# Expert weight streaming in the MoE phase: loads counted per expert, with the loader's, ScalarE's and index-table code adapted

A Trainium2 kernel in raw Bass, reviewed for correctness before it was run.

## The reference

~~~python
import jax
import jax.numpy as jnp
from jax import lax
import numpy as np
D_MODEL = 1024
BATCH = 1
SEQ = 256
DEPTH = 1
CHUNK = 64
HEAD_DIM = 64
N_RWKV_HEADS = 8
N_FOX_HEADS = 8
D_RWKV = N_RWKV_HEADS * HEAD_DIM
D_FOX = N_FOX_HEADS * HEAD_DIM
D_MIX = D_RWKV + D_FOX
DECAY_LORA = 64
AAA_LORA = 64
GATE_LORA = 128
R_OFF = 0
K_OFF = D_RWKV
V_OFF = 2 * D_RWKV
WD_OFF = 3 * D_RWKV
AD_OFF = WD_OFF + DECAY_LORA
GD_OFF = AD_OFF + AAA_LORA
RWKV_COLS = GD_OFF + GATE_LORA
FOX_COLS = 4 * D_FOX + N_FOX_HEADS
D_IN = RWKV_COLS + FOX_COLS
Q_BLOCK = 128
N_EXPERTS = 32
TOP_K = 4
D_EXPERT = D_MODEL
SWIGLU_ALPHA = 1.702
SWIGLU_LIMIT = 7.0
EXPERT_BLOCK = 256
NORM_EPS = 1e-6
GN_EPS = 64e-5
N_MOD = 6
kernel_name = 'hybrid_rwkv7_fox_moe_adaln_block'
def rms_norm(x, g):
    xf = x.astype(jnp.float32)
    y = xf * lax.rsqrt(jnp.mean(xf * xf, axis=-1, keepdims=True) + NORM_EPS)
    return (y * g.astype(jnp.float32)).astype(x.dtype)
def modulate(h, shift, scale):
    return h * (1 + scale[:, None, :]) + shift[:, None, :]
def rwkv7_mix(p, mu_shift, w0, w2, a0, a2, g2, k_k, k_a, r_k, gn_w, gn_b):
    B, S, _ = p.shape
    out_dtype = p.dtype
    pf = p.astype(jnp.float32)
    p_prev = jnp.pad(pf, ((0, 0), (1, 0), (0, 0)))[:, :-1]
    pf = pf + mu_shift * (p_prev - pf)
    r = pf[..., R_OFF:K_OFF]
    k = pf[..., K_OFF:V_OFF]
    v = pf[..., V_OFF:WD_OFF]
    wd = pf[..., WD_OFF:AD_OFF]
    ad = pf[..., AD_OFF:GD_OFF]
    gd = pf[..., GD_OFF:RWKV_COLS]
    w = -jax.nn.softplus(-(w0 + jnp.tanh(wd) @ w2)) - 0.5
    decay = jnp.exp(-jnp.exp(w))
    a = jax.nn.sigmoid(a0 + ad @ a2)
    g = jax.nn.sigmoid(gd) @ g2
    hs = lambda t: t.reshape(B, S, N_RWKV_HEADS, HEAD_DIM)
    kk = hs(k * k_k)
    kk = kk / jnp.maximum(jnp.sqrt(jnp.sum(kk * kk, axis=-1, keepdims=True)), 1e-12)
    k = k * (1 + (a - 1) * k_a)
    r_h, k_h, v_h, d_h, a_h = hs(r), hs(k), hs(v), hs(decay), hs(a)
    def step(state, inp):
        r_t, k_t, v_t, d_t, kk_t, a_t = inp
        sa = jnp.einsum('bhvk,bhk->bhv', state, -kk_t)
        state = (state * d_t[:, :, None, :]
                 + sa[..., None] * (kk_t * a_t)[:, :, None, :]
                 + v_t[..., None] * k_t[:, :, None, :])
        y_t = jnp.einsum('bhvk,bhk->bhv', state, r_t)
        return state, y_t
    xs = tuple(jnp.moveaxis(t, 1, 0) for t in (r_h, k_h, v_h, d_h, kk, a_h))
    s0 = jnp.zeros((B, N_RWKV_HEADS, HEAD_DIM, HEAD_DIM), jnp.float32)
    _, y = lax.scan(step, s0, xs)
    y = jnp.moveaxis(y, 0, 1)
    mean = jnp.mean(y, axis=-1, keepdims=True)
    var = jnp.mean(jnp.square(y - mean), axis=-1, keepdims=True)
    y = ((y - mean) * lax.rsqrt(var + GN_EPS)).reshape(B, S, D_RWKV) * gn_w + gn_b
    bonus = jnp.sum(r_h * k_h * r_k, axis=-1, keepdims=True) * v_h
    y = y + bonus.reshape(B, S, D_RWKV)
    return (y * g).astype(out_dtype)
def fox_mix(p, b_f, q_norm_g, k_norm_g, o_norm_g):
    B, S, _ = p.shape
    hs = lambda t: t.reshape(B, S, N_FOX_HEADS, HEAD_DIM)
    q = rms_norm(hs(p[..., 0:D_FOX]), q_norm_g)
    k = rms_norm(hs(p[..., D_FOX:2 * D_FOX]), k_norm_g)
    v = hs(p[..., 2 * D_FOX:3 * D_FOX])
    og = p[..., 3 * D_FOX:4 * D_FOX]
    log_f = jax.nn.log_sigmoid(p[..., 4 * D_FOX:].astype(jnp.float32) + b_f.astype(jnp.float32))
    cum = jnp.transpose(jnp.cumsum(log_f, axis=1), (0, 2, 1))
    q, k, v = (jnp.transpose(t, (0, 2, 1, 3)) for t in (q, k, v))
    scale = HEAD_DIM ** -0.5
    outs = []
    for blk in range(S // Q_BLOCK):
        q0 = blk * Q_BLOCK
        kv_len = q0 + Q_BLOCK
        qb = q[:, :, q0:kv_len]
        kb = k[:, :, :kv_len]
        vb = v[:, :, :kv_len]
        s = jnp.einsum('bhqd,bhkd->bhqk', qb, kb).astype(jnp.float32) * scale
        s = s + cum[:, :, q0:kv_len, None] - cum[:, :, None, :kv_len]
        mask = (q0 + jnp.arange(Q_BLOCK))[:, None] >= jnp.arange(kv_len)[None, :]
        s = jnp.where(mask, s, -jnp.inf)
        pr = jax.nn.softmax(s, axis=-1)
        outs.append(jnp.einsum('bhqk,bhkd->bhqd', pr.astype(vb.dtype), vb))
    o = jnp.transpose(jnp.concatenate(outs, axis=2), (0, 2, 1, 3))
    o = rms_norm(o, o_norm_g).reshape(B, S, D_FOX)
    return o * jax.nn.sigmoid(og)
def moe_ffn(h, w_router, b_router, w_gate_up, b_gate_up, w_down, b_down):
    B, S, D = h.shape
    T = B * S
    ht = h.reshape(T, D)
    logits = (ht @ w_router).astype(jnp.float32) + b_router.astype(jnp.float32)
    top_val, top_idx = lax.top_k(logits, TOP_K)
    gates = jax.nn.softmax(top_val, axis=-1)
    n_slots = T * TOP_K
    flat_e = top_idx.reshape(-1)
    flat_tok = jnp.arange(n_slots, dtype=jnp.int32) // TOP_K
    flat_gate = gates.reshape(-1)
    order = jnp.argsort(flat_e)
    sorted_e = flat_e[order]
    counts = jnp.zeros((N_EXPERTS,), jnp.int32).at[flat_e].add(1)
    starts = jnp.cumsum(counts) - counts
    padded = (counts + EXPERT_BLOCK - 1) // EXPERT_BLOCK * EXPERT_BLOCK
    pad_ends = jnp.cumsum(padded)
    pad_starts = pad_ends - padded
    dest = pad_starts[sorted_e] + (jnp.arange(n_slots, dtype=jnp.int32) - starts[sorted_e])
    n_blocks = -(-n_slots // EXPERT_BLOCK) + N_EXPERTS
    cap = n_blocks * EXPERT_BLOCK
    buf_tok = jnp.full((cap,), T, jnp.int32).at[dest].set(flat_tok[order])
    buf_gate = jnp.zeros((cap,), jnp.float32).at[dest].set(flat_gate[order])
    block_starts = jnp.arange(n_blocks, dtype=jnp.int32) * EXPERT_BLOCK
    block_e = jnp.minimum(jnp.searchsorted(pad_ends, block_starts, side='right'), N_EXPERTS - 1)
    h_pad = jnp.concatenate([ht, jnp.zeros((1, D), ht.dtype)], axis=0)
    xb = h_pad[buf_tok].reshape(n_blocks, EXPERT_BLOCK, D)
    def expert_block(args):
        xblk, e = args
        gu = xblk @ w_gate_up[e] + b_gate_up[e]
        gate = jnp.minimum(gu[:, :D_EXPERT], SWIGLU_LIMIT)
        up = jnp.clip(gu[:, D_EXPERT:], -SWIGLU_LIMIT, SWIGLU_LIMIT)
        act = gate * jax.nn.sigmoid(SWIGLU_ALPHA * gate) * (up + 1)
        return act @ w_down[e] + b_down[e]
    yb = lax.map(expert_block, (xb, block_e))
    y = yb.reshape(cap, D) * buf_gate[:, None].astype(yb.dtype)
    out = jax.ops.segment_sum(y, buf_tok, num_segments=T + 1)[:T]
    return out.reshape(B, S, D)
def setup_inputs(seed: int = 0):
    key = jax.random.key(seed)
    ks = jax.random.split(key, 32)
    f32 = jnp.float32
    L = DEPTH
    nrm = lambda k, shape, s: jax.random.normal(k, shape, f32) * s
    gain = lambda k, shape: 1.0 + 0.05 * jax.random.normal(k, shape, f32)
    return {
        'x': nrm(ks[0], (BATCH, SEQ, D_MODEL), 1.0),
        'c': nrm(ks[1], (BATCH, D_MODEL), 1.0),
        'w_ada': nrm(ks[2], (L, D_MODEL, N_MOD * D_MODEL), D_MODEL ** -0.5),
        'b_ada': nrm(ks[3], (L, N_MOD * D_MODEL), 0.02),
        'norm1_g': gain(ks[4], (L, D_MODEL)),
        'w_in': nrm(ks[5], (L, D_MODEL, D_IN), D_MODEL ** -0.5),
        'mu_shift': jax.random.uniform(ks[6], (L, RWKV_COLS), f32),
        'w0': jax.random.uniform(ks[7], (L, D_RWKV), f32, -6.0, -1.0),
        'w2': nrm(ks[8], (L, DECAY_LORA, D_RWKV), 0.5 * DECAY_LORA ** -0.5),
        'a0': nrm(ks[9], (L, D_RWKV), 0.5),
        'a2': nrm(ks[10], (L, AAA_LORA, D_RWKV), AAA_LORA ** -0.5),
        'g2': nrm(ks[11], (L, GATE_LORA, D_RWKV), GATE_LORA ** -0.5),
        'k_k': 0.85 + nrm(ks[12], (L, D_RWKV), 0.05),
        'k_a': gain(ks[13], (L, D_RWKV)),
        'r_k': nrm(ks[14], (L, N_RWKV_HEADS, HEAD_DIM), 0.1),
        'gn_w': gain(ks[15], (L, D_RWKV)),
        'gn_b': nrm(ks[16], (L, D_RWKV), 0.02),
        'b_f': jax.random.uniform(ks[17], (L, N_FOX_HEADS), f32, 1.0, 5.0),
        'q_norm_g': gain(ks[18], (L, HEAD_DIM)),
        'k_norm_g': gain(ks[19], (L, HEAD_DIM)),
        'o_norm_g': gain(ks[20], (L, HEAD_DIM)),
        'w_out': nrm(ks[21], (L, D_MIX, D_MODEL), D_MIX ** -0.5),
        'norm2_g': gain(ks[22], (L, D_MODEL)),
        'w_router': nrm(ks[23], (L, D_MODEL, N_EXPERTS), D_MODEL ** -0.5),
        'b_router': nrm(ks[24], (L, N_EXPERTS), 0.01),
        'w_gate_up': nrm(ks[25], (L, N_EXPERTS, D_MODEL, 2 * D_EXPERT), D_MODEL ** -0.5),
        'b_gate_up': nrm(ks[26], (L, N_EXPERTS, 2 * D_EXPERT), 0.02),
        'w_down': nrm(ks[27], (L, N_EXPERTS, D_EXPERT, D_MODEL), D_EXPERT ** -0.5),
        'b_down': nrm(ks[28], (L, N_EXPERTS, D_MODEL), 0.02),
        'final_g': gain(ks[29], (D_MODEL,)),
    }
def reference(x, c, w_ada, b_ada, norm1_g, w_in, mu_shift, w0, w2, a0, a2, g2, k_k, k_a,
              r_k, gn_w, gn_b, b_f, q_norm_g, k_norm_g, o_norm_g, w_out, norm2_g,
              w_router, b_router, w_gate_up, b_gate_up, w_down, b_down, final_g):
    c_act = jax.nn.silu(c)
    for l in range(DEPTH):
        mod = c_act @ w_ada[l] + b_ada[l]
        shift1, scale1, gate1, shift2, scale2, gate2 = jnp.split(mod, N_MOD, axis=-1)
        h = modulate(rms_norm(x, norm1_g[l]), shift1, scale1)
        p = h @ w_in[l]
        y_rwkv = rwkv7_mix(p[..., :RWKV_COLS], mu_shift[l], w0[l], w2[l], a0[l], a2[l], g2[l],
                           k_k[l], k_a[l], r_k[l], gn_w[l], gn_b[l])
        y_fox = fox_mix(p[..., RWKV_COLS:], b_f[l], q_norm_g[l], k_norm_g[l], o_norm_g[l])
        y = jnp.concatenate([y_rwkv, y_fox], axis=-1) @ w_out[l]
        x = x + gate1[:, None, :] * y
        h = modulate(rms_norm(x, norm2_g[l]), shift2, scale2)
        x = x + gate2[:, None, :] * moe_ffn(h, w_router[l], b_router[l], w_gate_up[l],
                                            b_gate_up[l], w_down[l], b_down[l])
    return rms_norm(x, final_g)
_drawn_inputs = setup_inputs
def setup_inputs(seed=0):
    import zlib
    import numpy as np
    out = dict(_drawn_inputs(seed))
    spreads = {}
    factors = {'gn_w': 2.972,
     'gn_b': 4.077,
     'q_norm_g': 4.365,
     'k_norm_g': 4.3,
     'b_router': 3.106,
     'b_gate_up': 6.822,
     'b_down': 8.0}
    for name, (base, spread) in spreads.items():
        noise = np.random.default_rng([zlib.crc32(name.encode()), seed]).standard_normal(out[name].shape)
        drawn = base * np.exp(spread * noise) if base else spread * noise
        out[name] = jnp.asarray(drawn.astype(out[name].dtype))
    for name, factor in factors.items():
        out[name] = (out[name] * factor).astype(out[name].dtype)
    return out
~~~

## The kernel before

This version passed the check below.

Parts that the change does not touch are left out, as marked.

~~~python
import concourse.bass as bass
from concourse import mybir
from contextlib import ExitStack
F32 = mybir.dt.float32
F32R = mybir.dt.float32r
I32 = mybir.dt.int32
I8 = mybir.dt.int8
U32 = mybir.dt.uint32
ALU = mybir.AluOpType
ACT = mybir.ActivationFunctionType
AX = mybir.AxisListType
P = 128
D = 1024
KT = D // P
T = 256
TT = T // P
HD = 64
NH = 8
NF = NH * HD // P
NC = 512
RT = 14
INT = 31
NU = NH * TT
NE = 32
TOPK = 4
CAP = 64
NI = NE + T * TOPK // CAP
RING = 6
NADA = 6 * D // NC
NROWS = NADA - 4
NIN = 8
NOUT = D // NC
EC = 6
LEVELS = (1, 2, 4, 8, 16, 32, 64)
STEPS = 4 * (len(LEVELS) - 1)
NORM_EPS = 1e-6
GN_EPS = 64e-5
EXPM05 = 0.6065306597126334
ALPHA = 1.702
LIMIT = 7.0
ROWS = [('c', 8), ('norm1_g', 8), ('mu_shift', 14), ('w0', 4), ('a0', 4), ('k_k', 4), ('k_a', 4),
        ('r_k', 4), ('gn_w', 4), ('gn_b', 4), ('q_norm_g', 1), ('k_norm_g', 1), ('o_norm_g', 1),
        ('b_ada', 16)]
ROW = {}
for _name, _n in ROWS:
    ROW[_name] = sum(n for m, n in ROWS[:len(ROW)])
NROW = sum(n for _, n in ROWS)
def build(nc, x, c, w_ada, b_ada, norm1_g, w_in, mu_shift, w0, w2, a0, a2, g2, k_k, k_a, r_k, gn_w,
          gn_b, b_f, q_norm_g, k_norm_g, o_norm_g, w_out, norm2_g, w_router, b_router, w_gate_up,
          b_gate_up, w_down, b_down, final_g, out, dbg=None):
    ctx = ExitStack()
    with ctx:
        sems = {}
        def S(name):
            if name not in sems:
                sems[name] = ctx.enter_context(nc.semaphore(name))
            return sems[name]
        def place(name, shape, dt, offset):
            n = 1 if dt == I8 else 4
            for d in shape[1:]:
                n *= d
            assert offset + n <= nc.sbuf_usable_end, (name, offset + n - nc.sbuf_usable_end)
            return nc.alloc_sbuf_tensor_at(name, list(shape), dt, offset=offset), offset + (n + 31) // 32 * 32
        class Region:
            def __init__(self, offset):
                self.at = offset
            def __call__(self, name, shape, dt=F32):
                t, self.at = place(name, shape, dt, self.at)
                return t
        both = Region((nc.sbuf_base + 63) // 64 * 64)
        raw = both("raw", [P, RING, KT, NC])
        ident = both("ident", [P, P])
        items = both("items", [1, NI + 2], I32)
        n_items = both("n_items", [1, 2], I32)
        pos = both("pos", [P, TT, NE])
        gates = both("gates", [P, TT, NE])
        slots = both("slots", [P, 2, CAP])
        base = both.at
        moe = Region(base)
        w_hi = moe("w_hi", [P, 2, KT, NC], F32R)
        w_lo = moe("w_lo", [P, 2, KT, NC], F32R)
        h_hi = moe("h_hi", [P, TT, D], F32R)
        h_lo = moe("h_lo", [P, TT, D], F32R)
        xT = moe("xT", [P, KT, 2, CAP], F32R)
        aT = moe("aT", [P, KT, 2, CAP], F32R)
        xg = moe("xg", [P, D])
        evac = moe("evac", [P, 3, NC])
        biasT = moe("biasT", [P, NE, 4, 4])
        bias_i = moe("bias_i", [P, 4, 4])
        onehot = moe("onehot", [P, TT, 2, CAP], F32R)
        gatehot = moe("gatehot", [P, TT, 2, CAP])
        scat = moe("scat", [P, T])
        gated = moe("gated", [P, 2, 4, CAP])
        sig = moe("sig", [P, 2, 4, CAP])
        ups = moe("ups", [P, 2, 4, CAP])
        SLOT = 4096
        def at_slot(n, name, shape, dt=F32, off=0):
            return place(name, shape, dt, base + n * SLOT + off)[0]
        pz = at_slot(0, "pz", [P, RT, T + 1])
        AR = at_slot(0, "AR", [P, NF, TT, 2, P])
        Kr = at_slot(2, "Kr", [P, NF, TT, P])
        nBr = at_slot(3, "nBr", [P, NF, TT, P])
        x_sb = at_slot(4, "x_sb", [P, TT, D])
# ... lines 104 to 111 left out
        LR = at_slot(4, "LR", [P, NU, 4, P])
        pf = at_slot(12, "pf", [P, 16, T])
        T_CHUNK = 3
# ... lines 115 to 122 left out
        XT_ = at_slot(3, "XT_", [P, 2, 4, P])
# ... lines 124 to 147 left out
        blk = tail("blk", [P, P])
        lrmask = tail("lrmask", [P, 2, P], I32)
        lev = tail("lev", [P, len(LEVELS), P], I8)
        levT = tail("levT", [P, len(LEVELS), P], I8)
# ... lines 152 to 168 left out
        TMV = at_slot(0, "TMV", [P, TT, NC])
        TA = at_slot(2, "TA", [P, NC], off=2048)
        MV = at_slot(1, "MV", [P, TT, NC])
        QT = at_slot(2, "QT", [P, NF, P])
# ... lines 173 to 198 left out
        nblk = rt("nblk", [P, NE])
        binc = rt("binc", [P, NE])
        bexc = rt("bexc", [P, NE])
        gT = rt("gT", [NE, T])
        stri = rt("stri", [P, P])
        iota_e = rt("iota_e", [P, NE])
        iota_i = rt("iota_i", [1, NI + 2])
        icmp = at_slot(20, "icmp", [1, NI + 2, NE])
        isum = rt("isum", [1, NI + 2])
        ss2 = rt("ss2", [P, 2])
        rs2 = rt("rs2", [P, 2])
# ... lines 210 to 215 left out
        mod_d = nc.dram_tensor("mod_rows", [4 * D], F32, kind="Internal").ap()
        x1_d = nc.dram_tensor("x1_rows", [T, D], F32, kind="Internal").ap()
        bank = [ctx.enter_context(nc.psum_tensor(f"bank{i}", [P, NC], F32)) for i in range(8)]
# ... lines 219 to 224 left out
        NS = len(stream)
# ... lines 226 to 228 left out
        def loaded(n):
            return S(f"w_loaded{n % RING}"), 16 * (n // RING + 1)
        def used(n):
            kind, j = stream[n]
            return {'ada': (S("ada_used"), j + 1), 'in': (S("p_mm"), min(4 * j + 4, INT)),
                    'out': (S("wo_mm"), TT * (j + 1))}[kind]
        def item_slot(cc):
            return (NS + cc) % RING
        def item_loaded(cc):
            return S(f"w_loaded{item_slot(cc)}"), 16 * ((NS + cc) // RING + 1)
        POOL_LO = [(1, 1), (5, 1)]
        DVE_LO = [(cc, h) for cc in range(EC) for h in range(2) if (cc, h) not in POOL_LO]
        def lo_done(i, cc, h):
            mine, name = (POOL_LO, "pool_lo") if (cc, h) in POOL_LO else (DVE_LO, "dve_lo")
            return S(name), i * len(mine) + mine.index((cc, h)) + 1
        def slot_free(i, cc):
            if (cc, 0) in POOL_LO or (cc, 1) in POOL_LO:
                return S("half_mm"), 2 * (EC * i + cc) + 2
            return lo_done(i, cc, 1)
        ACC = (2, 0, 1, 2, 0, 1)
        GU_COLS = [0, D, NC, D + NC]
        gu_view = w_gate_up[0].rearrange("e (k p) n -> e p k n", p=P)
        dn_view = w_down[0].rearrange("e (k p) n -> e p k n", p=P)
        def chunk_src(e, cc):
            if cc < 4:
                at0 = GU_COLS[cc]
                return gu_view[bass.ds(e, 1), :, :, at0:at0 + NC].rearrange("e p k n -> (e p) k n")
            return dn_view[bass.ds(e, 1), :, 4 * (cc - 4):4 * (cc - 3), :].rearrange("e p k n -> (e p) k n")
        def chunk_dst(cc):
            dst = raw[:, item_slot(cc), :, :]
            return dst if cc < 4 else dst.rearrange("p (k h) n -> p k (h n)", h=2)
        last = raw[:, item_slot(0), :, :].rearrange("p k n -> p (k n)")
        x1e, gate2, fg = last[:, 0:2 * D], last[:, 2 * D:3 * D], last[:, 3 * D:4 * D]
        def tile_of(h):
            return h // 2, slice(HD * (h % 2), HD * (h % 2) + HD)
        def colof(name, i=0, n=1):
            return colv[:, ROW[name] + i:ROW[name] + i + n]
        block = ctx.enter_context(nc.Block())
        @block.sync
        def _(sp):
            sp.dma_start(x_sb[:, :, :], x[0].rearrange("(t p) n -> p t n", p=P)).then_inc(S("x_in"), 16)
            for n, (kind, j) in enumerate(stream):
                if n >= RING:
                    sp.wait_ge(*used(n - RING))
                if n == 1:
                    sp.wait_ge(S("rows_in"), 16 * NROWDMA)
                    sp.wait_ge(S("lora_in"), 16 * 3)
                src = {'ada': w_ada, 'in': w_in, 'out': w_out}[kind][0]
                w = min(NC, src.shape[1] - j * NC)
                sp.dma_start(raw[:, n % RING, :, 0:w], wview(src)[:, :, j * NC:j * NC + w])\
                  .then_inc(S(f"w_loaded{n % RING}"), 16)
            for cc in range(EC):
                sp.wait_ge(*used(NS + cc - RING))
                if cc == T_CHUNK:
                    sp.wait_ge(S("tx_mm"), 3)
                sp.dma_start(chunk_dst(cc), chunk_src(0, cc))\
                  .then_inc(S(f"w_loaded{item_slot(cc)}"), 16)
            sp.wait_ge(S("items_ready"), 2)
            n_it = sp.value_load(n_items[0:1, 0:1], min_val=0, max_val=NI - NE) + NE
            with sp.Fori(1, n_it) as i:
                e = sp.value_load(items[0:1, bass.ds(i, 1)], min_val=0, max_val=NE - 1)
                for cc in range(EC):
                    sp.wait_ge(*slot_free(i - 1, cc))
                    sp.dma_start(chunk_dst(cc), chunk_src(e, cc))\
                      .then_inc(S(f"w_loaded{item_slot(cc)}"), 16)
            sp.wait_ge(*slot_free(n_it - 1, 0))
            sp.wait_ge(S("x1_out"), 16)
            sp.dma_start(x1e.rearrange("p (t n) -> p t n", t=TT), x1_d.rearrange("(t p) n -> p t n", p=P))\
              .then_inc(S("end_in"), 16)
            sp.dma_start(gate2, mod_d[3 * D:4 * D].partition_broadcast(P)).then_inc(S("end_in"), 16)
            sp.dma_start(fg, final_g.partition_broadcast(P)).then_inc(S("end_in"), 16)
            sp.wait_ge(S("out_ready"), TT)
            sp.dma_start(out[0].rearrange("(t p) n -> p t n", p=P), yo[:, :, :]).then_inc(S("out_done"), 16)
            sp.wait_ge(S("out_done"), 16)
        @block.gpsimd
        def _(pool):
            made = [0]
            def step(ins):
                made[0] += 1
                ins.then_inc(S("pool_step"), 1)
                pool.wait_ge(S("pool_step"), made[0])
            g = nc.gpsimd
            def keep(t, pattern, base_, mult, op=ALU.is_ge, fill=0.0):
                step(g.affine_select(out=t, in_=t, compare_op=op, fill=fill, base=base_,
                                     pattern=pattern, channel_multiplier=mult))
            step(g.memset(ident[:, :], 0.0))
            keep(ident[:, :], [[-1, P]], 0, 1, ALU.not_equal, 1.0)
            step(g.memset(pick[:, :], 0.0))
            step(g.memset(pick[:, NROWS:NROWS + 1], 1.0))
            g.memset(ones[:, :], 1.0).then_inc(S("consts"), 1)
            step(g.memset(blk[:, :], 1.0))
# ... lines 320 to 335 left out
            g.iota(slots[:, :, :], pattern=[[0, 2], [1, CAP]], base=0, channel_multiplier=0,
                   allow_small_or_imprecise_dtypes=True).then_inc(S("consts"), 1)
            pool.wait_ge(*used(NS + T_CHUNK - RING))
            for t in (Ti, TiT):
                g.tensor_copy(t[:, :, :], ident[:, :].unsqueeze(1).to_broadcast([P, NU, P]))\
                 .then_inc(S("T_ident"), 1)
            pool.wait_ge(S("ew_done"), 1)
            pool.wait_ge(S("tm_T"), 2)
            g.memset(LR[:, :, :, :], 0.0).then_inc(S("LR_zero"), 1)
            pool.wait_ge(S("y_mm"), 3)
            pool.wait_ge(S("mod_out"), 16)
            pool.dma_start(x1[:, :, :], x[0].rearrange("(t p) n -> p t n", p=P)).then_inc(S("late_in"), 16)
            for n, t in enumerate((gate1, shift2, scale2)):
                pool.dma_start(t[:, :], mod_d[n * D:(n + 1) * D].partition_broadcast(P))\
                    .then_inc(S("late_in"), 16)
            pool.dma_start(n2g[:, :], norm2_g[0].partition_broadcast(P)).then_inc(S("late_in"), 16)
            pool.dma_start(wr[:, :, :], wview(w_router[0])).then_inc(S("late2_in"), 16)
            pool.dma_start(bdn[:, :], b_down[0]).then_inc(S("late2_in"), 16)
            pool.dma_start(bgu[:, :], b_gate_up[0]).then_inc(S("late2_in"), 16)
            pool.dma_start(brt[:, :], b_router[0].partition_broadcast(P)).then_inc(S("late2_in"), 16)
            step(g.memset(stri[:, :], 1.0))
            keep(stri[:, :], [[1, P]], -1, -1)
            g.iota(iota_e[:, :], pattern=[[1, NE]], base=0, channel_multiplier=0,
                   allow_small_or_imprecise_dtypes=True).then_inc(S("late_consts"), 1)
            g.iota(iota_i[:, :], pattern=[[1, NI + 2]], base=0, channel_multiplier=0,
                   allow_small_or_imprecise_dtypes=True).then_inc(S("late_consts"), 1)
            pool.wait_ge(S("x1_ready"), 4)
            pool.dma_start(x1_d.rearrange("(t p) n -> p t n", p=P), x1[:, :, :]).then_inc(S("x1_out"), 16)
            pool.wait_ge(S("x1_out"), 16)
            def select(i):
                e_i = pool.value_load(items[0:1, bass.ds(i, 1)], min_val=0, max_val=NE - 1)
                pool.wait_ge(S("onehot_ready"), i + 1)
                for t in range(TT):
                    ins = g.tensor_tensor(gatehot[:, t, :, :], onehot[:, t, :, :].bitcast(F32),
                                          gates[:, t, bass.ds(e_i, 1)].unsqueeze(2).to_broadcast([P, 2, CAP]),
                                          ALU.mult)
                ins.then_inc(S("gatehot_ready"), 1)
            def lo(i, cc, h):
                pool.wait_ge(S("hi_ready"), 2 * (EC * i + cc) + h + 1)
                part = slice(4 * h, 4 * h + 4)
                g.tensor_tensor(w_lo[:, cc % 2, part, :], raw[:, item_slot(cc), part, :],
                                w_hi[:, cc % 2, part, :].bitcast(F32), ALU.subtract).then_inc(S("pool_lo"), 1)
            def weigh(i):
                pool.wait_ge(S("st_mm"), i + 1)
                select(i + 1)
            def item(i):
                lo(i, 1, 1)
                lo(i, 5, 1)
                weigh(i)
            pool.wait_ge(S("items_ready"), 2)
            n_it = pool.value_load(n_items[0:1, 0:1], min_val=0, max_val=NI - NE) + NE
            pool.wait_ge(S("moe_free"), 1)
            select(0)
            item(0)
            with pool.Fori(1, n_it) as i:
                item(i)
        @block.scalar
        def _(act_e):
            a = nc.scalar
            nrows = 0
            for name, src in (('c', c[0]), ('norm1_g', norm1_g[0]), ('mu_shift', mu_shift[0]), ('w0', w0[0]),
                              ('a0', a0[0]), ('k_k', k_k[0]), ('k_a', k_a[0]), ('gn_w', gn_w[0]),
                              ('gn_b', gn_b[0]), ('b_ada', b_ada[0, 0:2 * D])):
                n = src.shape[0] // P
                act_e.dma_start(rowv[ROW[name]:ROW[name] + n, :], src.rearrange("(r n) -> r n", n=P))\
                     .then_inc(S("rows_in"), 16)
                nrows += 1
            act_e.dma_start(rowv[ROW['r_k']:ROW['r_k'] + 4, :], r_k[0].rearrange("(r h) n -> r (h n)", h=2))\
                 .then_inc(S("rows_in"), 16)
            nrows += 1
            for name, src in (('q_norm_g', q_norm_g), ('k_norm_g', k_norm_g), ('o_norm_g', o_norm_g)):
                for half in range(2):
                    act_e.dma_start(rowv[ROW[name]:ROW[name] + 1, HD * half:HD * half + HD], src)\
                         .then_inc(S("rows_in"), 16)
                    nrows += 1
            assert nrows == NROWDMA
            act_e.dma_start(lora_w[0:HD, :], w2[0]).then_inc(S("lora_in"), 16)
            act_e.dma_start(lora_w[HD:P, :], a2[0]).then_inc(S("lora_in"), 16)
# ... lines 414 to 546 left out
                a.activation(yT[:, 2 * t:2 * t + 2, :], bank[t][:, :].rearrange("p (m t) -> p m t", m=2),
                             ACT.Copy).then_inc(S("yT_ready"), 1)
            act_e.wait_ge(S("yc_ready"), 1)
            a.activation(ysq[:, :, :], yT[:, :, :], ACT.Square).then_inc(S("ysq_ready"), 1)
            act_e.wait_ge(S("yms"), 1)
            a.activation(yrs[:, :, :], yrs[:, :, :], ACT.Sqrt).then_inc(S("yrms"), 1)
            for t in range(TT):
                act_e.wait_ge(S("x1_ready"), 3 + t)
                if t:
                    act_e.wait_ge(S("ss_ready"), TT + t)
                a.activation(x1q[:, :], x1[:, t, :], ACT.Square, accum_out=ss2[:, t:t + 1])\
                 .then_inc(S("ss_ready"), 1)
            act_e.wait_ge(S("ms_ready"), 2)
            a.activation(rs2[:, :], ss2[:, :], ACT.Sqrt).then_inc(S("rms_ready"), 1)
            for t in range(TT):
                act_e.wait_ge(S("h2_ready"), t + 1)
                a.activation(h_hi[:, t, :], h2[:, t, :], ACT.Copy).then_inc(S("hhi_ready"), 1)
            for n in range(4):
                act_e.wait_ge(S("h2_T"), n + 1)
                a.activation(h2T[:, 2 * n:2 * n + 2, :], bank[2 + n][:, :].rearrange("p (k t) -> p k t", k=2),
                             ACT.Copy).then_inc(S("h2T_ready"), 1)
            act_e.wait_ge(S("tdiff"), 1)
            a.activation(texp[:, :, :], texp[:, :, :], ACT.Exp).then_inc(S("texp_ready"), 1)
            act_e.wait_ge(S("gT_mm"), 1)
            a.activation(gT[:, :], bank[3][0:NE, 0:T], ACT.Copy).then_inc(S("gT_ready"), 1)
            def hi(i, cc, h):
                q = EC * i + cc
                if h == 0:
                    act_e.wait_ge(S(f"w_loaded{item_slot(cc)}"), item_loaded(cc)[1] + 16 * i)
                if not isinstance(i, int) or q >= 2:
                    act_e.wait_ge(S("half_mm"), 2 * q - 3 + h)
                a.activation(w_hi[:, cc % 2, 4 * h:4 * h + 4, :], raw[:, item_slot(cc), 4 * h:4 * h + 4, :],
                             ACT.Copy).then_inc(S("hi_ready"), 1)
            def take_acc(i, n):
                act_e.wait_ge(S("half_mm"), 2 * EC * i + 2 * min(n, 5) + 2 + 2 * (n == 4))
                looped = not isinstance(i, int)
                if n >= 3:
                    act_e.wait_ge(S("turned"), 4 * i + n - 2)
                elif n == 0 and looped:
                    act_e.wait_ge(S("turned"), 4 * i)
                elif looped:
                    act_e.wait_ge(S("scattered"), 2 * i - 2 + n)
                a.activation(evac[:, n % 3, :], bank[ACC[n]][:, :], ACT.Copy).then_inc(S("acc_ev"), 1)
            def take_xg(i, half):
                act_e.wait_ge(S("xg_mm"), 2 * i + half + 1)
                a.activation(xg[:, half * NC:(half + 1) * NC], bank[3][:, :], ACT.Copy).then_inc(S("xg_ready"), 1)
            def take_xT(i):
                act_e.wait_ge(S("xT_mm"), i + 1)
                a.activation(xT[:, :, 0, :], bank[3][:, :].rearrange("p (k c) -> p k c", k=KT), ACT.Copy)\
                 .then_inc(S("xThi_ready"), 1)
            def sigmoid(i, pair):
                act_e.wait_ge(S("gate_ready"), 2 * i + pair + 1)
                a.activation(sig[:, pair, :, :], gated[:, pair, :, :], ACT.Sigmoid, scale=ALPHA).then_inc(S("sig_ready"), 1)
            def act_hi(i, pair):
                act_e.wait_ge(S("act_ready"), 2 * i + pair + 1)
                a.activation(aT[:, 4 * pair:4 * pair + 4, 0, :], gated[:, pair, :, :], ACT.Copy)\
                 .then_inc(S("aThi_ready"), 1)
            def take_scat(i):
                act_e.wait_ge(S("st_mm"), i + 1)
                if not isinstance(i, int):
                    act_e.wait_ge(S("scattered"), 2 * i)
                a.activation(scat[:, :], bank[3][:, 0:T], ACT.Copy).then_inc(S("scat_ready"), 1)
            def item(i, first):
                hi(i, 0, 0)
                take_xT(i)
                hi(i, 0, 1)
                hi(i, 1, 0)
                hi(i, 1, 1)
                if not first:
                    take_acc(i - 1, 4)
                hi(i, 2, 0)
                if not first:
                    take_acc(i - 1, 5)
                hi(i, 2, 1)
                take_acc(i, 0)
                hi(i, 3, 0)
                take_acc(i, 1)
                hi(i, 3, 1)
                hi(i, 4, 0)
                hi(i, 4, 1)
                take_acc(i, 2)
                sigmoid(i, 0)
                take_scat(i)
                hi(i, 5, 0)
                act_hi(i, 0)
                take_xg(i + 1, 0)
                take_acc(i, 3)
                hi(i, 5, 1)
                sigmoid(i, 1)
                take_xg(i + 1, 1)
                act_hi(i, 1)
            act_e.wait_ge(S("items_ready"), 2)
            n_it = act_e.value_load(n_items[0:1, 0:1], min_val=0, max_val=NI - NE) + NE
            act_e.wait_ge(S("moe_free"), 1)
            act_e.wait_ge(S("init_mm"), 1)
            act_e.wait_ge(S("x1_out"), 16)
            take_xg(0, 0)
            take_xg(0, 1)
            item(0, True)
            with act_e.Fori(1, n_it) as i:
                item(i, False)
            take_acc(n_it - 1, 4)
            take_acc(n_it - 1, 5)
            for t in range(TT):
                act_e.wait_ge(S("xo_ready"), t + 1)
                if t:
                    act_e.wait_ge(S("ss_ready"), 2 * TT + t)
                a.activation(yq[:, :], yo[:, t, :], ACT.Square, accum_out=ss3[:, t:t + 1])\
                 .then_inc(S("ss_ready"), 1)
            act_e.wait_ge(S("ms_ready"), 3)
            a.activation(rs3[:, :], ss3[:, :], ACT.Sqrt).then_inc(S("rms_ready"), 1)
        @block.vector
        def _(dve):
            v = nc.vector
            made = [0]
            def step(ins):
                made[0] += 1
                ins.then_inc(S("dve_step"), 1)
                dve.wait_ge(S("dve_step"), made[0])
            def ts(out_, in_, s1, s2, op0, op1=None):
                return v.tensor_scalar(out_, in_, s1, s2, op0, op1) if op1 is not None \
                    else v.tensor_scalar(out_, in_, s1, None, op0)
            def stt(out_, in0, s, in1, op0, op1):
                return v.scalar_tensor_tensor(out=out_, in0=in0, scalar=s, in1=in1, op0=op0, op1=op1)
# ... lines 671 to 674 left out
            dve.wait_ge(S("colv_ready"), 1)
            step(ts(colof('q_norm_g'), colof('q_norm_g'), HD ** -0.5, None, ALU.mult))
            dve.wait_ge(S("ss_ready"), TT)
            ts(ss[:, :], ss[:, :], 1.0 / D, NORM_EPS, ALU.mult, ALU.add).then_inc(S("ms_ready"), 1)
            dve.wait_ge(S("rms_ready"), 1)
            step(v.reciprocal(rs[:, :], rs[:, :]))
            for t in range(TT):
                ts(x_sb[:, t, :], x_sb[:, t, :], rs[:, t:t + 1], None, ALU.mult).then_inc(S("xn_ready"), 1)
            dve.wait_ge(S("csig"), 1)
            step(tt(csil[:, :], csil[:, :], colof('c', 0, 8), ALU.mult))
            def ada(j):
# ... lines 686 to 690 left out
                for k in range(KT):
                    w = raw[:, slot_of(n), k, :]
                    i = stt(o, w, csil[:, k:k + 1], o, ALU.mult, ALU.add) if k \
                        else ts(o, w, csil[:, k:k + 1], None, ALU.mult)
                    if k < KT - 1:
                        step(i)
# ... lines 697 to 721 left out
            dve.wait_ge(S("lora_ev"), 6)
            step(ts(logd[:, :, :], logd[:, :, :], -EXPM05, None, ALU.mult))
            for m in range(NF):
                i = ts(kk_f[:, m, :], k_f[:, m, :], colof('k_k', m), None, ALU.mult)
            step(i)
            tt(dtmp[:, :, :], kk_f[:, :, :], kk_f[:, :, :], ALU.mult).then_inc(S("kksq_ready"), 1)
            ada(9)
            dve.wait_ge(S("kknorm"), 2)
            step(ts(e_b[:, :, :], e_b[:, :, :], 1e-12, None, ALU.max))
            step(v.reciprocal(e_b[:, :, :], e_b[:, :, :]))
            step(tt(kk_f[:, :, :], kk_f[:, :, :], e_b[:, :, :], ALU.mult))
# ... lines 733 to 781 left out
            dve.wait_ge(S("p_ev"), INT)
            step(ts(ncum[:, :], fz[:, :], -1.0, None, ALU.mult))
            tt(ncum[:, :], ncum[:, :], fz[:, :], ALU.min).then_inc(S("fabs"), 1)
            dve.wait_ge(S("tm_src"), 3)
# ... lines 786 to 821 left out
            def weigh(h):
# ... lines 823 to 831 left out
                step(v.tensor_reduce(rmax[:, h % 2, 1:2], p_h[:, P:3 * P], AX.X, ALU.max))
                ts(rmax[:, h % 2, :], rmax[:, h % 2, :], -1.0, None, ALU.mult).then_inc(S("smax"), 1)
            def normalize(h):
                p_h = pr[:, h % 2, :]
                dve.wait_ge(S("sexp"), h + 1)
                step(v.reciprocal(rinv[:, h % 2, :], rsum[:, h % 2, :]))
                ts(p_h[:, 0:P], p_h[:, 0:P], rinv[:, h % 2, 0:1], None, ALU.mult)
                ts(p_h[:, P:3 * P], p_h[:, P:3 * P], rinv[:, h % 2, 1:2], None, ALU.mult)\
                    .then_inc(S("pr_ready"), 1)
            for s in range(STEPS):
# ... lines 842 to 911 left out
            for cc in range(4):
                tile0 = (0, 8, 4, 12)[cc]
                i = ts(biasT[:, :, cc, :].rearrange("p e s -> p s e"), bT[:, tile0:tile0 + 4, :], float(cc % 2),
                       None, ALU.add)
            i.then_inc(S("biasT_ready"), 1)
            dve.wait_ge(S("late2_in"), 16 * 4)
# ... lines 918 to 930 left out
            dve.wait_ge(S("texp_ready"), 1)
            step(v.tensor_reduce(tsum[:, :], texp[:, :, :], AX.X, ALU.add))
            step(v.reciprocal(tsum[:, :], tsum[:, :]))
            step(tt(texp[:, :, :], texp[:, :, :], tsum[:, :].unsqueeze(2).to_broadcast([P, TT, TOPK]), ALU.mult))
            for t in range(TT):
                for k in range(TOPK):
                    i = ts(gk[:, t, k, :], iota_e[:, :], idxf[:, t, k:k + 1], texp[:, t, k:k + 1],
                           ALU.is_equal, ALU.mult)
            step(i)
            step(v.tensor_reduce(gates[:, :, :], gk[:, :, :, :].rearrange("p t k e -> p t e k"), AX.X, ALU.add))
            ts(sel[:, :, :], gates[:, :, :], 0.0, None, ALU.is_gt).then_inc(S("sel_ready"), 1)
            dve.wait_ge(S("rank_mm"), 1)
            step(v.tensor_copy(cnt[:, :], bank[2][:, 2 * NE:3 * NE]))
            for j in range(4):
                i = ts(ge[:, j, :], cnt[:, :], float(CAP * j), None, ALU.is_gt if j else ALU.is_ge)
            step(i)
            step(v.tensor_reduce(nblk[:, :], ge[:, :, :].rearrange("p j e -> p e j"), AX.X, ALU.add))
            step(v.tensor_tensor_scan(binc[:, :], ones[:, 0:NE], nblk[:, :], 0.0, ALU.mult, ALU.add))
            step(tt(bexc[:, :], binc[:, :], nblk[:, :], ALU.subtract))
            step(ts(bexc[:, :], bexc[:, :], float(CAP), None, ALU.mult))
            step(tt(pos[:, :, :], bank[2][:, 0:TT * NE].rearrange("p (t e) -> p t e", t=TT),
                    bexc[:, :].unsqueeze(1).to_broadcast([P, TT, NE]), ALU.add))
            step(stt(pos[:, :, :], pos[:, :, :], 1.0, sel[:, :, :], ALU.add, ALU.mult))
            step(ts(pos[:, :, :], pos[:, :, :], -1.0, None, ALU.add))
            step(tt(icmp[:, :, :], binc[0:1, :].unsqueeze(1).to_broadcast([1, NI + 2, NE]),
                    iota_i[:, :].unsqueeze(2).to_broadcast([1, NI + 2, NE]), ALU.is_le))
            step(v.tensor_reduce(isum[:, :], icmp[:, :, :], AX.X, ALU.add))
            ts(items[:, :], isum[:, :], float(NE - 1), None, ALU.min).then_inc(S("items_ready"), 1)
            ts(n_items[:, :], binc[0:1, NE - 1:NE].to_broadcast([1, 2]), float(-NE), None, ALU.add).then_inc(S("items_ready"), 1)
            dve.wait_ge(S("items_ready"), 2)
            dve.wait_ge(S("biasT_ready"), 1)
            v.memset(ss2[:, :], 0.0).then_inc(S("moe_free"), 1)
            K = 10
            class Body:
                def __init__(self, i):
                    self.i, self.at = i, {}
                def step(self, name, ins):
                    self.at[name] = len(self.at) + 1
                    ins.then_inc(S("item_step"), 1)
                def wait(self, name):
                    dve.wait_ge(S("item_step"), self.i * K + self.at[name])
            def lo(i, cc, h):
                dve.wait_ge(S("hi_ready"), 2 * (EC * i + cc) + h + 1)
                part = slice(4 * h, 4 * h + 4)
                tt(w_lo[:, cc % 2, part, :], raw[:, item_slot(cc), part, :],
                   w_hi[:, cc % 2, part, :].bitcast(F32), ALU.subtract).then_inc(S("dve_lo"), 1)
            def select(i):
                e_i = dve.value_load(items[0:1, bass.ds(i, 1)], min_val=0, max_val=NE - 1)
                for t in range(TT):
                    ins = ts(onehot[:, t, :, :], slots[:, :, :], pos[:, t, bass.ds(e_i, 1)], None, ALU.is_equal)
                ins.then_inc(S("onehot_ready"), 1)
            def pick_bias(i, body):
                e = dve.value_load(items[0:1, bass.ds(i, 1)], min_val=0, max_val=NE - 1)
                body.step("bias", v.tensor_copy(bias_i[:, :, :].rearrange("p c s -> p (c s)"),
                                                biasT[:, bass.ds(e, 1), :, :].rearrange("p e c s -> p (e c s)")))
            def pick_tokens(i, body):
                dve.wait_ge(S("gatehot_ready"), i + 1)
                body.step("slots", ts(slots[:, :, :], slots[:, :, :], float(CAP), None, ALU.add))
                body.wait("slots")
                select(i + 1)
# ... lines 991 to 993 left out
            def join_a(i, cc, body):
                dst, b = joined(cc)
                dve.wait_ge(S("turned"), 4 * i + cc + 1)
                if cc == 0:
                    body.wait("bias")
                if not isinstance(i, int):
                    dve.wait_ge(S("aT_ready"), 2 * i - 1 + cc // 2)
                body.step(f"a{cc}", tt(dst, b[:, :, 0, :], bias_i[:, cc, :].unsqueeze(2).to_broadcast([P, 4, CAP]),
# ... lines 1002 to 1006 left out
            def gate_min(i, pair):
                dve.wait_ge(S("tr_ev"), 4 * i + 2 * pair + 1)
                ts(gated[:, pair, :, :], gated[:, pair, :, :], LIMIT, None, ALU.min).then_inc(S("gate_ready"), 1)
            def up_clip(i, pair, body):
                dve.wait_ge(S("tr_ev"), 4 * i + 2 * pair + 2)
# ... lines 1012 to 1064 left out
            select(0)
            n_it = dve.value_load(n_items[0:1, 0:1], min_val=0, max_val=NI - NE) + NE
            item(0)
            with dve.Fori(1, n_it) as i:
                item(i)
            dve.wait_ge(S("end_in"), 16 * 3)
            dve.wait_ge(S("scattered"), 2 * n_it)
            for t in range(TT):
                for half in range(NOUT):
# ... lines 1074 to 1084 left out
        def _(pe):
# ... lines 1086 to 1115 left out
            def mod_row(j):
# ... lines 1117 to 1123 left out
                i.then_inc(S("acc_used"), 1)
            def head_sums(src, banks, done, acc_=None):
                for t in range(2):
                    mm(bank[banks[t]][:, :], blk[:, :], src[:, 2 * t:2 * t + 2, :].rearrange("p m t -> p (m t)"),
# ... lines 1128 to 1370 left out
            def gather(i, half):
                pe.wait_ge(S("onehot_ready"), i + 1)
                if not isinstance(i, int):
                    pe.wait_ge(*((S("scat_ready"), i) if half == 0 else (S("xg_ready"), 2 * i + 1)))
                elif half == 0 and i:
# ... lines 1376 to 1396 left out
            def multiply(i, cc, h, quarters=(0, 1)):
                q = EC * i + cc
                looped = not isinstance(i, int)
                if h == 0 and 0 in quarters:
                    if cc == 0:
# ... lines 1402 to 1433 left out
            def scatter(i, half, last_=False):
# ... lines 1435 to 1439 left out
                g.then_inc(S("scattered"), 1)
            def item(i, first):
                multiply(i, 0, 0, (0,))
                turn_gates(i)
                multiply(i, 0, 0, (1,))
                multiply(i, 0, 1)
                if not first:
                    scatter(i - 1, 0)
                multiply(i, 1, 0)
                multiply(i, 1, 1, (0,))
                turn(i, 0)
                multiply(i, 1, 1, (1,))
                multiply(i, 2, 0)
                turn(i, 1)
                multiply(i, 2, 1)
                if not first:
                    scatter(i - 1, 1)
                multiply(i, 3, 0)
                turn(i, 2)
                gather(i + 1, 0)
                multiply(i, 3, 1)
                gather(i + 1, 1)
                turn(i, 3)
                multiply(i, 4, 0)
                multiply(i, 4, 1, (0,))
                turn_tokens(i + 1)
                multiply(i, 4, 1, (1,))
                multiply(i, 5, 0)
                multiply(i, 5, 1)
            pe.wait_ge(S("items_ready"), 2)
            n_it = pe.value_load(n_items[0:1, 0:1], min_val=0, max_val=NI - NE) + NE
            pe.wait_ge(S("hlo_ready"), TT)
            gather(0, 0)
            gather(0, 1)
            turn_tokens(0)
            item(0, True)
            with pe.Fori(1, n_it) as i:
                item(i, False)
            scatter(n_it - 1, 0, True)
            scatter(n_it - 1, 1, True)
NROWDMA = 17
def kernel(**inputs):
    import numpy as np
    import concourse.bacc as bacc
    from concourse.bass_utils import run_bass_kernel_spmd
    nc = bacc.Bacc("TRN2", target_bir_lowering=False, num_devices=1)
    arrays, args = {}, []
    for name in _INS:
        a = np.ascontiguousarray(inputs[name])
        arrays[f"in_{name}"] = a
        args.append(nc.dram_tensor(f"in_{name}", a.shape, mybir.dt.from_np(a.dtype), kind="ExternalInput").ap())
    args.append(nc.dram_tensor("out", (1, T, D), F32, kind="ExternalOutput").ap())
    build(nc, *args)
    r = run_bass_kernel_spmd(nc, [arrays], core_ids=[0])
    return r.results[0]["out"]
_INS = ['x', 'c', 'w_ada', 'b_ada', 'norm1_g', 'w_in', 'mu_shift', 'w0', 'w2', 'a0', 'a2', 'g2', 'k_k', 'k_a',
        'r_k', 'gn_w', 'gn_b', 'b_f', 'q_norm_g', 'k_norm_g', 'o_norm_g', 'w_out', 'norm2_g', 'w_router',
        'b_router', 'w_gate_up', 'b_gate_up', 'w_down', 'b_down', 'final_g']
~~~

## The change

The MoE phase walks a list of items, each one expert with a block of 64 slots, and used to fetch the expert's six weight chunks for every item. The new version fetches them once per expert and keeps them in the six ring slots while all items of that expert run. A new table `last_item` tells the sync engine which item must have released a slot before the next expert's chunk may land. ScalarE now waits on the load semaphores by expert number, read from `items`.

~~~diff
--- before.py
+++ after.py
@@ -71,8 +71,9 @@
         raw = both("raw", [P, RING, KT, NC])
         ident = both("ident", [P, P])
         items = both("items", [1, NI + 2], I32)
         n_items = both("n_items", [1, 2], I32)
+        last_item = both("last_item", [1, NE], I32)
         pos = both("pos", [P, TT, NE])
         gates = both("gates", [P, TT, NE])
         slots = both("slots", [P, 2, CAP])
         base = both.at
@@ -282,14 +283,14 @@
                 if cc == T_CHUNK:
                     sp.wait_ge(S("tx_mm"), 3)
                 sp.dma_start(chunk_dst(cc), chunk_src(0, cc))\
                   .then_inc(S(f"w_loaded{item_slot(cc)}"), 16)
-            sp.wait_ge(S("items_ready"), 2)
+            sp.wait_ge(S("items_ready"), 3)
             n_it = sp.value_load(n_items[0:1, 0:1], min_val=0, max_val=NI - NE) + NE
-            with sp.Fori(1, n_it) as i:
-                e = sp.value_load(items[0:1, bass.ds(i, 1)], min_val=0, max_val=NE - 1)
+            with sp.Fori(1, NE) as e:
+                before = sp.value_load(last_item[0:1, bass.ds(e - 1, 1)], min_val=0, max_val=NI)
                 for cc in range(EC):
-                    sp.wait_ge(*slot_free(i - 1, cc))
+                    sp.wait_ge(*slot_free(before, cc))
                     sp.dma_start(chunk_dst(cc), chunk_src(e, cc))\
                       .then_inc(S(f"w_loaded{item_slot(cc)}"), 16)
             sp.wait_ge(*slot_free(n_it - 1, 0))
             sp.wait_ge(S("x1_out"), 16)
@@ -381,9 +382,9 @@
             def item(i):
                 lo(i, 1, 1)
                 lo(i, 5, 1)
                 weigh(i)
-            pool.wait_ge(S("items_ready"), 2)
+            pool.wait_ge(S("items_ready"), 3)
             n_it = pool.value_load(n_items[0:1, 0:1], min_val=0, max_val=NI - NE) + NE
             pool.wait_ge(S("moe_free"), 1)
             select(0)
             item(0)
@@ -571,9 +572,9 @@
             a.activation(gT[:, :], bank[3][0:NE, 0:T], ACT.Copy).then_inc(S("gT_ready"), 1)
             def hi(i, cc, h):
                 q = EC * i + cc
                 if h == 0:
-                    act_e.wait_ge(S(f"w_loaded{item_slot(cc)}"), item_loaded(cc)[1] + 16 * i)
+                    act_e.wait_ge(S(f"w_loaded{item_slot(cc)}"), item_loaded(cc)[1] + 16 * expert[0])
                 if not isinstance(i, int) or q >= 2:
                     act_e.wait_ge(S("half_mm"), 2 * q - 3 + h)
                 a.activation(w_hi[:, cc % 2, 4 * h:4 * h + 4, :], raw[:, item_slot(cc), 4 * h:4 * h + 4, :],
                              ACT.Copy).then_inc(S("hi_ready"), 1)
@@ -605,9 +606,12 @@
                 act_e.wait_ge(S("st_mm"), i + 1)
                 if not isinstance(i, int):
                     act_e.wait_ge(S("scattered"), 2 * i)
                 a.activation(scat[:, :], bank[3][:, 0:T], ACT.Copy).then_inc(S("scat_ready"), 1)
+            expert = [0]
             def item(i, first):
+                if not first:
+                    expert[0] = act_e.value_load(items[0:1, bass.ds(i, 1)], min_val=0, max_val=NE - 1)
                 hi(i, 0, 0)
                 take_xT(i)
                 hi(i, 0, 1)
                 hi(i, 1, 0)
@@ -634,9 +638,9 @@
                 hi(i, 5, 1)
                 sigmoid(i, 1)
                 take_xg(i + 1, 1)
                 act_hi(i, 1)
-            act_e.wait_ge(S("items_ready"), 2)
+            act_e.wait_ge(S("items_ready"), 3)
             n_it = act_e.value_load(n_items[0:1, 0:1], min_val=0, max_val=NI - NE) + NE
             act_e.wait_ge(S("moe_free"), 1)
             act_e.wait_ge(S("init_mm"), 1)
             act_e.wait_ge(S("x1_out"), 16)
@@ -955,10 +959,11 @@
             step(tt(icmp[:, :, :], binc[0:1, :].unsqueeze(1).to_broadcast([1, NI + 2, NE]),
                     iota_i[:, :].unsqueeze(2).to_broadcast([1, NI + 2, NE]), ALU.is_le))
             step(v.tensor_reduce(isum[:, :], icmp[:, :, :], AX.X, ALU.add))
             ts(items[:, :], isum[:, :], float(NE - 1), None, ALU.min).then_inc(S("items_ready"), 1)
+            ts(last_item[:, :], binc[0:1, :], -1.0, None, ALU.add).then_inc(S("items_ready"), 1)
             ts(n_items[:, :], binc[0:1, NE - 1:NE].to_broadcast([1, 2]), float(-NE), None, ALU.add).then_inc(S("items_ready"), 1)
-            dve.wait_ge(S("items_ready"), 2)
+            dve.wait_ge(S("items_ready"), 3)
             dve.wait_ge(S("biasT_ready"), 1)
             v.memset(ss2[:, :], 0.0).then_inc(S("moe_free"), 1)
             K = 10
             class Body:
@@ -1465,9 +1470,9 @@
                 turn_tokens(i + 1)
                 multiply(i, 4, 1, (1,))
                 multiply(i, 5, 0)
                 multiply(i, 5, 1)
-            pe.wait_ge(S("items_ready"), 2)
+            pe.wait_ge(S("items_ready"), 3)
             n_it = pe.value_load(n_items[0:1, 0:1], min_val=0, max_val=NI - NE) + NE
             pe.wait_ge(S("hlo_ready"), TT)
             gather(0, 0)
             gather(0, 1)
~~~

## The check

The check is the build for the chip, then a run in the instruction-level simulator with its race detector on. The run must end, and the outputs must be finite and agree with the reference within bounds. The ways it can end:

A. it passes
B. a data race: two accesses to the same memory (SBUF, PSUM or DRAM) that nothing orders, a PSUM bank conflict among them
C. a semaphore race: a wait that different increments can meet, or an increment or clear that is not ordered with a wait and can change what the wait sees
D. deadlock or hang: instructions wait on each other for ever, whether the build finds the cycle, the simulator stops, or the run times out
E. NaN or inf turns up in an output or on the way
F. wrong values: finite, but they differ from the reference by more than the check allows
G. a read of memory that was never written or still holds another tile's data, or an access out of bounds
H. the build refuses the kernel: no space, an operand or instruction that the hardware rules do not allow, or a check of the builder such as low-precision accumulation
I. the chip stops the program with an error

## The review, before the run

**Index table.** `ge` with `j = 0` uses `is_ge` against 0, so every `nblk` is at least 1 and at most 4. No expert is skipped, and `binc` rises strictly. `items[i]` counts the entries of `binc` that are at most `i`, so item 0 is expert 0. The last item of expert e is `binc[e] - 1`, which is what `last_item` holds. Its value is at most 47, inside `max_val=NI`. The fp32 to int32 conversion is exact, as for `n_items`.

**`items_ready`.** Three VectorE writes now each add 1. All five engines wait for 3, so `items`, `last_item` and `n_items` have all landed before any `value_load`. `binc` is complete through `step(...)`. VectorE also waits for 3 before it increments `moe_free`, so `binc` is not overwritten under the read. `last_item` lies in `both`, outside the overlaid phase regions.

**Ring slots, load to read.** `item_loaded(cc)[1]` covers the expert 0 load. Trip e of the sync loop adds 16 once per slot, so expert e is present at `item_loaded(cc)[1] + 16 * e`. ScalarE waits for exactly that with `expert[0]`. It is the Python integer 0 for item 0 and is reloaded at the top of each loop trip. For a second item of one expert the wait is already met, and the bytes are the same. In the MoE phase the other raw readers shown are the `lo` functions on VectorE and GpSimd, which wait on `hi_ready`.

**Ring slots, read to overwrite.** Trip e waits on `slot_free(before, cc)` with `before = last_item[e-1]`.
- For cc 0, 2, 3 and 4 this is `dve_lo` at `10 * before + index + 1`. It follows both `lo` halves, each of which follows its `hi`.
- For cc 1 and 5 it is `half_mm` at `12 * before + 2 * cc + 2`. Those matmuls need the Pool `lo`.

Earlier items of that expert precede these in each engine's order. With items 4 and 5 both on one expert, the next load into chunk 1's slot waits for `half_mm >= 64`, item 5's count, not item 4's 52. Nothing shown in the loop writes `raw`, so keeping the chunk is sound.

**Semaphore sharing.** The Trainium skill's page "DMA: Bandwidth & Descriptors" warns that two transfers in flight on one semaphore can satisfy a wait early. Here the next transfer on `w_loaded{slot}` starts only after the preceding expert's data has been waited for and read, so one transfer per semaphore is in flight.

**Progress.** The sync loop makes 31 trips and the compute loops make `n_it - 1`. Each engine has its own `Fori`, and the waits shown carry absolute counts, so unequal trips need no pairing. A repeated item needs no new load, and the first item of expert e needs only items up to `before`. No cycle appears. After the loop, `slot_free(n_it - 1, 0)` protects the reuse of chunk 0's slot for `x1e`, `gate2` and `fg`. The last item belongs to expert 31, whose load has been consumed by then.

**Indices.** `e` runs 1 to 31 and `e - 1` runs 0 to 30, inside the 32 entries and the 32 experts. Arithmetic on loop variables and on loaded values was already used in waits and in `bass.ds`.

**Space.** `last_item` costs 128 bytes per partition and moves `base` by that much. By the shown shapes, `both` is now 100224 bytes and `moe` 111680, together 211904. Against 208 KiB (212992) that leaves 1088 bytes less `sbuf_base`. The `tail` and `rt` regions shift by the same amount and are only partly shown. `icmp` is parked in a slot, which hints that space there is short. This is the place that deserves the least trust, since the assertion in `place` would refuse the build.

**Numerics.** Every item computes from the same weights and in the same order as before.

Chances: A 86%, B 2%, C 2%, D 3%, E 0.5%, F 1%, G 1%, H 4%, I 0.5%.

Forecast: A

## The result

The version passed the check.

## Which parts matter

Each of these was run through the same check:

- the change without its part at lines 286 to 291 (from `sp.wait_ge(S("items_ready"), 2)`) of the kernel before: failed with a data race ("RaceCondition: Single-core race (core 0) / READ(n_items_52) without proper synchronization with prior op WRITE(n_items_52) which is DVE instruction #397, but this READ is only synchronized with DVE instructions through #396. / Prior Instruction I-1933 : DVE TensorScalarPtr out=[dt.int32@n_items_52_set:[[2, 1], [1, 2]]] in=[dt.float32@binc_169_set+31:[[32, 1], [0, 2]], -32] op0=AluOpType.add reverse0=False op1=AluOpType.bypass reverse1=False apply_transpose=False is_tensor_scalar_addr=False is_scalar_tensor_tensor=False is_tensor_tensor_scan=False negate_")
- the change without its part at lines 385 to 575 (from `pool.wait_ge(S("items_ready"), 2)`) of the kernel before: failed with a data race ("RaceCondition: Single-core race (core 0) / READ(n_items_52) without proper synchronization with prior op WRITE(n_items_52) which is DVE instruction #397, but this READ is only synchronized with DVE instructions through #396. / Prior Instruction I-1931 : DVE TensorScalarPtr out=[dt.int32@n_items_52_set:[[2, 1], [1, 2]]] in=[dt.float32@binc_169_set+31:[[32, 1], [0, 2]], -32] op0=AluOpType.add reverse0=False op1=AluOpType.bypass reverse1=False apply_transpose=False is_tensor_scalar_addr=False is_scalar_tensor_tensor=False is_tensor_tensor_scan=False negate_")
- the change without its part at lines 959 to 1469 (from `ts(n_items[:, :], binc[0:1, NE - 1:NE].to_broadcast([1, 2]), float(-NE`) of the kernel before: deadlocked ("DeadlockException: Deadlock detected! / simulate(): machine quiescent with 36 timeline(s) still parked — deadlock: /   core 0 I-1965: parked on SemWait { wait: SyncWait { sync_type: semaphore, id: 135, ant_name: Some("hi_ready"), wait_mode: sem_ge_imm, wait_value: Some(1), wait_reg: None }, receive_overhead_ns: 7 }")

## Why

The change holds because two counts agree: the increments of `items_ready` against its waits, and the loads per ring slot against the waits by expert number. The runs with a part left out settle the first. The second rests on the code.

**`items_ready`.** VectorE makes three increments in this order: `items`, `last_item`, `n_items`. All five engines wait for 3, so every table has landed before any `value_load`.
- With the sync hunk left out, that engine still waits for 2. The items and `last_item` writes meet that count, and the read of `n_items` is ordered only "through #396", while the write to `n_items` is "DVE instruction #397". That is the data race.
- With the hunks from the GpSimd wait to ScalarE's `hi` left out, the same race on `n_items` is reported.
- With the VectorE and TensorE hunks left out, only two increments exist. ScalarE's `act_e.wait_ge(S("items_ready"), 3)` stands before `item(0, True)`, whose `hi(i, 0, 0)` makes the first `hi_ready` increment. The parked wait asks for `hi_ready` at 1. It therefore waits for ScalarE, which waits for a third increment that nothing makes. This is a missing increment, not a cycle.

**Load before read.** Sync trip e adds 16 to each slot's semaphore once. ScalarE waits for `item_loaded(cc)[1] + 16 * expert[0]`, with `expert[0]` read from `items`. A second item of one expert finds its wait already met.

Keeping `16 * i` would make the first such item wait for the next expert's load. That load waits through `last_item` for this item or a later one of the same expert, so the two would hang; after expert 31 there is no next load at all (not run alone: the second run left this line out too, but stopped first at the race).

**Read before overwrite.** `sp.wait_ge(*slot_free(before, cc))` uses the item number `binc[e-1] - 1`, the last item of the preceding expert.
- Dropping the `-1.0` would name the first item of expert e itself, which needs the load being held back: a hang (not run).
- Using `e - 1` as the item number would release the slot too early once an earlier expert has two items (not run).

**No expert is skipped.** The line `ALU.is_gt if j else ALU.is_ge` gives every expert at least one item. With `is_gt` for `j = 0`, an expert without tokens would get a load that ScalarE never waits for, and the next load could overlap it on the same slot and semaphore. An empty expert 0 would also put -1 in `last_item`, below `min_val=0` (not run).

**Space.** The 128 extra bytes per partition shift every later region. The build accepted the kernel, so the assertion in `place` held.

**Not settled.** No output shows `n_it`. If no expert had more than 64 tokens, there were 32 items, `last_item[e]` equalled e, and keeping a chunk across items was never exercised. The first two runs stopped at the `n_items` race, so neither tests the per-expert loop or the expert-numbered wait by itself. Any gain in time is not shown either.

## On a chip

No chip run is shown. The Trainium skill's page "DMA: Bandwidth & Descriptors" says a load's 16 increments count up to 16 engines that finish independently, so only the full count means that the data has landed; by the code shown, and if the matmuls of chunks 1 and 5 wait as inferred, each slot's semaphore has one load in flight in this phase and is waited on at the full count. Whether fewer loads shorten the run on a chip is shown by nothing above.

## The review in hindsight

The forecast was right. The deciding step was to treat the change as two counting problems. That the increments of `items_ready` and its waits must agree is what the three partial runs confirm: each leaves the increments and some waits out of step, and each fails. The second step set one load per expert against `16 * expert[0]`, and `before` against `slot_free`. The figures given for chunk 1's slot, 64 for item 5 against 52 for item 4, follow from `2 * (EC * i + cc) + 2`.

Two real weaknesses remain. The review wrote "Those matmuls need the Pool `lo`" as a fact, though most of the body of `multiply` is among the lines left out; it should have been marked as inferred. It also never asked whether the check's data gives any expert more than 64 tokens. The argument covers that case, but a pass alone would not show that the reuse ran.

Space was named as the place of least trust because `sbuf_base` and part of the later regions were unknown. The build accepted it.

## What to carry to other kernels

When one more write, with an increment of its own, joins a group announced by a shared semaphore, raise every wait that has to cover the whole group together with the increments. The runs show both sides: a wait left at 2 raced with the third write, and waits of 3 with two increments hung. When loads change from one per item to one per group, check that the loader's release wait counts items, up to the last item of the preceding group, and the consumer's load wait counts groups, and that a slot's semaphore still has only one load in flight.
